# A change to a kernel

A Trainium2 kernel in raw Bass. Each change is traced through the code before it is run; then its result is given, and at the end why.

## The inputs

From the reference program:

~~~python
D_MODEL = 1024
BATCH = 1
SEQ = 256
DEPTH = 1
D_MIX = D_MODEL
D_CONF = D_MIX // 4
D_ATT = D_MIX // 4
D_SC = D_MIX // 4
D_POOL = D_MIX - D_CONF - D_ATT - D_SC
HEAD_DIM = 64
N_ATT_HEADS = D_ATT // HEAD_DIM
CONF_KERNEL = 31
SC_KERNEL = 3
POOL_WINDOWS = (2, 4, 8, 16)
N_POOL_GROUPS = len(POOL_WINDOWS)
POOL_GROUP_DIM = D_POOL // N_POOL_GROUPS
D_FF = 4 * D_MODEL
D_PLE = 256
Q_BLOCK = 128
EPS = 1e-6
SPLITS = (2 * D_CONF, D_ATT, D_ATT, D_ATT, N_ATT_HEADS, D_SC, D_SC, D_SC, D_POOL)
D_IN = sum(SPLITS)
SPLIT_IDX = tuple(int(s) for s in np.cumsum(SPLITS)[:-1])
DEPTH_2 = 2
N_EVEN = (DEPTH_2 + 1) // 2
N_ODD = DEPTH_2 // 2
ROPE_THETA = 10000.0
MLA_HEADS = 8
MLA_Q_LORA = 384
MLA_KV_LORA = 256
MLA_NOPE = 64
MLA_ROPE = 32
MLA_V = 64
DIFF_HEADS = 4
DIFF_HD = 64
DIFF_V = 2 * DIFF_HD
A_IN = MLA_Q_LORA + MLA_KV_LORA + MLA_ROPE + 2 * DIFF_HEADS * 2 * DIFF_HD + DIFF_HEADS * DIFF_V
A_MIX = MLA_HEADS * MLA_V + DIFF_HEADS * DIFF_V
SSM_HEADS = 8
def setup_inputs(seed=0):
    out = dict(first_inputs(seed))
    for name, value in second_inputs(seed + 1).items():
        if name != "x":
            out[name + "_2"] = value
    return out
def setup_inputs(seed=0):
    import zlib
    import numpy as np
    out = dict(_drawn_inputs(seed))
    spreads = {}
    factors = {'b_forget': 8.0,
     'conf_ln_g': 2.872,
     'conf_ln_b': 7.677,
     'pool_scale': 2.773,
     'g_ple_pre': 5.235,
     'a_q_norm_2': 8.0,
     'a_kv_norm_2': 8.0,
     'a_lq1_2': 5.757,
     'a_lk1_2': 200.0,
     'a_subln_2': 9.11,
     's_conv_b_2': 6.762,
     's_d_2': 200.0,
     's_norm_2': 39.65,
     'h_g_norm_2': 72.714,
     'h_lower_bound_2': 8.0,
     'norm_ffn_2': 5.936,
     'a_lq2_2': 5.433,
     'a_lk2_2': 4.901,
     's_dt_bias_2': 8.0,
     's_a_log_2': 8.0}
    for name, (base, spread) in spreads.items():
        noise = np.random.default_rng([zlib.crc32(name.encode()), seed]).standard_normal(out[name].shape)
        drawn = base * np.exp(spread * noise) if base else spread * noise
        out[name] = jnp.asarray(drawn.astype(out[name].dtype))
    for name, factor in factors.items():
        out[name] = (out[name] * factor).astype(out[name].dtype)
    return out
~~~

## The kernel

This version passes the check below. Parts that the changes do not touch are left out, as marked.

~~~python
from contextlib import ExitStack
import numpy as np
import concourse.bass as bass
from concourse import mybir
ALU = mybir.AluOpType
ACT = mybir.ActivationFunctionType
F32 = mybir.dt.float32
F32R = mybir.dt.float32r
BF16 = mybir.dt.bfloat16
I32 = mybir.dt.int32
AX = mybir.AxisListType.X
EPS = 1e-6
# ... lines 13 to 58 left out
    def up(self, name, *step):
        s, by = STEPS_OF.get(name, name), 16 if name.startswith("dma") else 1
        n = self.now.get(s, 0) + by
        self.now[s] = n
        assert self.value.setdefault((name, step), n) == n, (name, step)
        return self.semaphore(s), by
    def at(self, name, *step):
        return self.semaphore(STEPS_OF.get(name, name)), self.value[name, step] if self.filled else 1
# ... lines 67 to 74 left out
HALF = (slice(0, 512), slice(512, 1024))
def tokens(tb):
    return slice(128 * tb, 128 * tb + 128)
def program(nc, D, out):
    with ExitStack() as ctx:
# ... lines 80 to 87 left out
        up, at = tally.up, tally.at
        ps = [ctx.enter_context(nc.psum_tensor(f"ps{i}", [128, 512], F32)) for i in range(8)]
# ... lines 90 to 95 left out
        xf = sb("xf", [128, 8, 256])
        xhl = sb("xhl", [128, 8, 2, 256], F32R)
        xh, xl = (xhl[:, :, i, :] for i in range(2))
# ... lines 99 to 154 left out
        sc.at = 9088
# ... lines 156 to 226 left out
        S = {}
# ... lines 228 to 260 left out
        def halves_ready(i):
            return at("dve_lo", i)
# ... lines 263 to 276 left out
        ACC = {1: ((6, 0), (7, 2)), 2: ((6, 0), (3, 1)), 3: ((7, 2), (3, 1)), 4: ((4, 2), (7, 3)), 5: ((7, 1), (0, 2)),
# ... lines 278 to 303 left out
        def tensor(e):
            def mm(o, a, b, start, stop):
                return e.matmul(o, a, b, start=start, stop=stop, skip_group_check=True)
# ... lines 307 to 312 left out
            def weight(i):
                return [y.rearrange("p (k n) -> p k n", k=slots[i][1]) for y in (high_of(i), low_of(i))]
            def feat(i, o, between=None):
                wH, wL = weight(i)
                kt, nt = slots[i][1], slots[i][2] // 128
                e.wait_ge(*at("act_high", i))
                for t in range(nt):
# ... lines 320 to 323 left out
                    if t == 0:
                        e.wait_ge(*halves_ready(i))
# ... lines 326 to 329 left out
                d.then_inc(*up("pe_slot", i))
            def feat_parts(i, banks):
                wH, wL = weight(i)
                kt = slots[i][1]
                e.wait_ge(*at("act_high", i))
                for t in range(2):
# ... lines 336 to 338 left out
                    if t == 0:
                        e.wait_ge(*halves_ready(i))
                    for k in range(kt):
                        d = mm(ps[banks[t]][:, 0:256], wL[:, k, c], xh[:, k, :], False, k == kt - 1)
                d.then_inc(*up("pe_slot", i))
            def tok(i, outs, tb, k0=0, first=True, final=True, x=(xh, xl), x_low=None, free=()):
                wH, wL = weight(i)
                kt, s = slots[i][1], tokens(tb)
                if tb == 0:
                    e.wait_ge(*at("act_high", i))
# ... lines 349 to 358 left out
                if tb == 0:
                    e.wait_ge(*halves_ready(i))
# ... lines 361 to 363 left out
                if tb == 1:
                    d.then_inc(*up("pe_slot", i))
                return d
            def tok_pair(i, bank, tb, early=False, x_low=None, between=(None, None), singly=False):
# ... lines 368 to 371 left out
                if tb == 0:
                    e.wait_ge(*at("act_high", i))
                if early:
                    for j in (i, i + 1):
                        if j > i:
                            e.wait_ge(*at("act_high", j))
                        for k in range(8):
                            mm(o[:, place(i, j)], xh[:, k, s], weight(j)[0][:, k, :], j == i and k == 0, False)
                else:
                    if tb == 0:
                        e.wait_ge(*at("act_high", i + 1))
# ... lines 383 to 390 left out
                if singly:
                    e.wait_ge(*halves_ready(i))
                    for j in (i, i + 1):
                        for k in range(8):
                            if j > i and k in (0, 4):
                                e.wait_ge(*(halves_ready(j) if k else at("dve_lo_half", j)))
# ... lines 397 to 402 left out
                if tb == 0:
                    e.wait_ge(*halves_ready(i))
                    e.wait_ge(*halves_ready(i + 1))
                for k in range(8 - tb):
                    d = mm(both, xh[:, k, s], wL[:, k, :, :], False, k == 7)
                if tb == 1:
                    for j in (i, i + 1):
                        d = mm(o[:, place(i, j)], xh[:, 7, s], weight(j)[1][:, 7, :], False, True)
                        d.then_inc(*up("pe_slot", j))
# ... lines 412 to 421 left out
            def project(n, sl, i, tb, order, x_low=None, free=()):
                tok(sl[i], sums(n, tb), tb, 2 * i, i == order[0], False, x_low=x_low, free=free)
            def project_half(n, sl, i, tb, half, x_low=None, between=None):
                s, c, o = tokens(tb), HALF[half], ps[ACC[n][tb][half]][:, :]
                wH, wL = weight(sl[i])
                if (tb, half) == (0, 0):
                    e.wait_ge(*at("act_high", sl[i]))
                for k in range(2):
                    mm(o, xh[:, 2 * i + k, s], wH[:, k, c], False, False)
                if x_low:
                    e.wait_ge(*x_low)
                for k in range(2):
                    mm(o, xl[:, 2 * i + k, s], wH[:, k, c], False, False)
                if between:
                    between()
                if (tb, half) == (0, 0):
                    e.wait_ge(*halves_ready(sl[i]))
                for k in range(2):
                    d = mm(o, xh[:, 2 * i + k, s], wL[:, k, c], False, k == 1)
                d.then_inc(*(up("pe_slot", sl[i]) if (tb, half) == (1, 1) else up("pe_sums", n, tb, half)))
            def project_end(n, sl, tb, half, order, x_low=None, between=None):
                s, c, o = tokens(tb), HALF[half], ps[ACC[n][tb][half]][:, :]
                for i in order[2:]:
                    wH, wL = weight(sl[i])
                    if (tb, half) == (0, 0):
                        e.wait_ge(*at("act_high", sl[i]))
                    for x in (xh, xl):
                        if x is xl and i == order[2] and x_low:
# ... lines 450 to 452 left out
                        if between and i == order[2] and x is xh:
                            between()
                    if (n, i, tb) == (6, order[3], 0):
                        e.wait_ge(*(halves_ready(sl[i]) if half else at("dve_lo_half", sl[i])))
                    elif (tb, half) == (0, 0):
                        e.wait_ge(*halves_ready(sl[i]))
                    for k in range(2):
                        d = mm(o, xh[:, 2 * i + k, s], wL[:, k, c], False, i == order[3] and k == 1)
                    if (tb, half) == (1, 1):
                        d.then_inc(*up("pe_slot", sl[i]))
# ... lines 463 to 471 left out
            def first_mixer():
# ... lines 473 to 483 left out
                wH, wL = weight(S["a"])
                for n, (w, x) in enumerate(((wH, xh), (wH, xl), (wL, xh))):
                    for t in range(2):
                        if n == 0:
                            e.wait_ge(*(at("act_high", 0) if t else at("pool_first_high")))
                        elif n == 2:
                            e.wait_ge(*(halves_ready(S["a"]) if t else at("dve_first_low")))
# ... lines 491 to 495 left out
                d.then_inc(*up("pe_slot", S["a"]))
                feat(S["b"], ps[5])
                for n, (w, x) in enumerate(((wfr[0], xh), (wfr[0], xl), (wfr[1], xh))):
# ... lines 499 to 569 left out
                forget_turn(0)
                forget_turn(1)
                feat(S["sb"], ps[3])
                sl, order = S["out"], (3, 2, 1, 0)
                e.wait_ge(*at("act_forget_turned", 1))
                forget_logits(3)
                e.wait_ge(*at("dve_forget_max", 2, 1))
                forget_mix(0)
                e.wait_ge(*at("dve_forget_max", 1, 1))
# ... lines 579 to 615 stand in the diff
                project_half(1, sl, 0, 1, 0)
                norm_turn(1, 0)
                project_half(1, sl, 0, 1, 1)
            def ffn(l):
                ups, down, n, gated = UP[l], DOWN[l], len(DOWN[l]), l != "ff"
                head, s = HEADS[l], NORM[l]
                def head_pair(tb, c):
                    turning = lambda: norm_turn(s, 1)
                    d = tok_pair(ups[c][0] if gated else ups[2 * c][0], HEAD[l][tb][c], tb, (tb, c) == (0, 0),
# ... lines 625 to 637 left out
                def down_block(j, tb, halves=(0, 1)):
                    x = [y[:, j % 3, :].rearrange("p (k n) -> p k n", k=2) for y in (fh, fl)]
                    tok(down[j], [(ps[ACC[s_next][tb][c]][:, :], HALF[c]) for c in halves], tb, 0, j == 0, False, x)
                def down_end(tb, half):
                    for j in range(n - 3, n):
                        wH, wL = weight(down[j])
                        if (tb, half) == (0, 0):
                            e.wait_ge(*halves_ready(down[j]))
                            e.wait_ge(*at("dve_hidden_low", l, j))
                        for k in range(2):
                            c = slice(256 * k + 128 * tb, 256 * k + 128 * tb + 128)
                            d = mm3(ps[ACC[s_next][tb][half]][:, :], fh[:, j % 3, c], fl[:, j % 3, c], wH[:, k, HALF[half]],
                                    wL[:, k, HALF[half]], False, j == n - 1 and k == 1)
                        if (tb, half) == (1, 1):
                            d.then_inc(*up("pe_slot", down[j]))
                    if (tb, half) != (1, 1):
                        d.then_inc(*up("pe_sums", s_next, tb, half))
                def down_end_blocks():
                    for j in range(n - 3, n):
                        wH, wL = weight(down[j])
                        for half in range(2):
                            for k in range(2):
# ... lines 660 to 662 left out
                                d = mm3(ps[ACC[s_next][1][half]][:, :], fh[:, j % 3, c], fl[:, j % 3, c], wH[:, k, HALF[half]],
                                        wL[:, k, HALF[half]], False, j == n - 1 and k == 1)
                            if (j, half) == (n - 1, 0):
                                d.then_inc(*up("pe_sums", s_next, 1, 0))
                        d.then_inc(*up("pe_slot", down[j]))
# ... lines 668 to 725 left out
            def gate():
                bank, order = ((4, 5), (6, 0)), (0, 1, 2, 3)
                e.wait_ge(*at("dve_p_low"))
                d = tok(S["proj"], [(ps[bank[0][c]][:, :], HALF[c]) for c in range(2)], 0, x=phl)
                d.then_inc(*up("pe_proj"))
                norm_turn(2, 0)
                tok(S["proj"], [(ps[bank[1][c]][:, :], HALF[c]) for c in range(2)], 1, x=phl)
                e.wait_ge(*at("act_xh", 2, 0, 1))
                project(3, S["gate"], order[0], 0, order, free=(at("dve_xl", 2, 0, 0), at("dve_xl", 2, 0, 1)))
                for i in order[1:3]:
                    project(3, S["gate"], i, 0, order)
# ... lines 737 to 741 left out
                for i in order[:3]:
                    project(3, S["gate"], i, 1, order, at("dve_xl", 2, 1, 1) if i == order[0] else None)
# ... lines 744 to 760 left out
            def differential(tb, name, i, part):
                j, s, o = S[name][i], tokens(tb), ps[{"dq": (7, 2), "dk": (3, 1)}[name][tb]]
                w = weight(j)[part == 2]
                if tb == 0 and part == 0:
                    e.wait_ge(*at("act_high", j))
                elif tb == 0 and part == 2:
                    e.wait_ge(*halves_ready(j))
                for k in range(4):
                    d = mm(o[:, :], (xl if part == 1 else xh)[:, 4 * i + k, s], w[:, k, :], i == part == 0 and k == 0,
                           i == 1 and part == 2 and k == 3)
                if part == 2:
                    if tb == 1:
                        d.then_inc(*up("pe_slot", j))
# ... lines 774 to 800 left out
            def attention():
# ... lines 802 to 940 left out
                sl, order = S["aout"], (2, 3, 0, 1)
# ... lines 942 to 959 left out
            def recurrent():
# ... lines 961 to 1100 left out
                sl, order = S["sout"], (0, 1, 2, 3)
                e.wait_ge(*at("act_silu", 1))
                e.wait_ge(*at("act_part_high", 6, 0, 0))
# ... lines 1104 to 1106 left out
                e.wait_ge(*at("act_part_high", 6, 0, 1))
                project(6, sl, 0, 1, order, at("dve_mix3_low", 0, 1))
                e.wait_ge(*at("act_part_high", 6, 1, 0))
# ... lines 1110 to 1123 left out
        def scalar(e):
# ... lines 1125 to 1133 left out
            def highs(upto):
                while high[0] <= min(upto, len(slots) - 1):
                    i = high[0]
                    e.wait_ge(*at(f"dma_raw{i % NRAW}", i))
                    if i >= NW:
                        e.wait_ge(*at("pe_slot", i - NW))
                    e.activation(high_of(i), raw_of(i), ACT.Copy).then_inc(*up("act_high", i))
                    high[0] += 1
            def norm_high(n, tb):
                for c in range(2):
# ... lines 1144 to 1149 left out
                    e.activation(xh[:, 4 * c:4 * c + 4, tokens(tb)], x, ACT.Copy).then_inc(*up("act_xh", n, tb, c))
            def part_high(t0, t1, tb, step):
                e.activation(xh[:, t0:t1, tokens(tb)], xf[:, t0:t1, tokens(tb)], ACT.Copy).then_inc(*up("act_part_high", *step))
            def norm_squares(n, tb):
                for c in range(2):
# ... lines 1155 to 1158 left out
                    square(("norm", n, tb, c), h[:, tb, HALF[c]], st[:, 3 * tb + c:3 * tb + c + 1], 1.0 / 32)
            def post_squares(n, tb):
                for c in range(2):
                    if n < 3:
                        e.wait_ge(*sums_ready(n, tb, c))
                        src = ps[ACC[n][tb][c]][:, :]
                    else:
                        e.wait_ge(*at("dve_embed", tb, c))
                        src = e0[:, tb, HALF[c]]
# ... lines 1168 to 1188 left out
            def first_mixer():
# ... lines 1190 to 1192 left out
                e.activation(hs[:, 1, HALF[0]], h[:, 1, HALF[0]], ACT.Identity, scale=st[:, 5:6]).then_inc(*up("act_hs", 0))
# ... lines 1194 to 1197 left out
                e.activation(y, x, ACT.Copy).then_inc(*up("act_high", 0))
# ... lines 1199 to 1202 left out
                e.activation(wfz[0], wfg, ACT.Copy).then_inc(*up("act_forget_high"))
# ... lines 1204 to 1206 left out
                for i, (o, c) in enumerate(((idb, C_ID), (mtb, C_MT))):
                    e.activation(o[:, :], C(c), ACT.Copy).then_inc(*up("act_masks", i))
                e.wait_ge(*at("pe_slot", S["b"]))
# ... lines 1210 to 1219 left out
                e.wait_ge(*at("pe_slot", S["q"]))
                for i in range(2):
                    r = slice(64 * i, 64 * i + 64)
                    e.activation(qm.rearrange("p (t i) n -> p t i n", i=2)[r, :, i, :],
                                 ps[7][r, :].rearrange("p (t n) -> p t n", t=2), ACT.Copy, scale=0.125).then_inc(*up("act_q", i))
                taps(10, 12)
                e.wait_ge(*at("pe_slot", S["k"]))
                for i in range(2):
                    r = slice(64 * i, 64 * i + 64)
                    e.activation(kx.rearrange("p (t i) n -> p t i n", i=2)[r, :, i, :],
                                 ps[0][r, :].rearrange("p (t n) -> p t n", t=2), ACT.Copy).then_inc(*up("act_k", i))
                highs(7)
                e.wait_ge(*at("pe_slot", S["p"]))
                for tb in range(2):
                    d = e.activation(vs[:, tb, :], ps[1 + tb][:, place(S["v"], S["v"])], ACT.Copy)
                d.then_inc(*up("act_v"))
                taps(12, 14)
                e.wait_ge(*at("pe_slot", S["p"]))
                for tb in range(2):
                    d = e.activation(pv[:, tb, :], ps[1 + tb][:, place(S["v"], S["p"])], ACT.Copy)
# ... lines 1240 to 1242 left out
                e.wait_ge(*at("pe_slot", S["h"]))
                e.activation(hsb, ps[3][:, :], ACT.Copy).then_inc(*up("act_short_h"))
                highs(9)
                for t in range(2):
                    e.wait_ge(*at("pe_band", t))
                    for i in range(2):
                        r = slice(64 * i, 64 * i + 64)
                        e.activation(dT[r, t, :], ps[(5, 4)[t]][r, 256 * i:256 * i + 256], ACT.Copy).then_inc(
# ... lines 1251 to 1257 left out
                def forget_turned(i):
# ... lines 1259 to 1261 left out
                    e.activation(PTf[:, i % 3, :], ps[(4, 5, 5, 4)[i]][:, 0:384], ACT.Copy).then_inc(*up("act_forget_turned", i))
                def forget_out(i):
                    r = slice(64 * (i % 2), 64 * (i % 2) + 64)
                    e.wait_ge(*at("pe_forget_mixed", i))
                    e.activation(xf[r, 2 + i // 2, :], ps[(1, 3, 5, 1)[i]][r, 0:256], ACT.Copy).then_inc(
# ... lines 1267 to 1279 left out
                for t in range(2):
                    e.activation(xf[:, 6 + t, :], ps[2][:, 256 * t:256 * t + 256], ACT.Identity, scale=P("pool_scale", t)).then_inc(
# ... lines 1282 to 1289 left out
                e.wait_ge(*at("pe_slot", S["sb"]))
                e.wait_ge(*at("act_pool_out", 1))
                for tb in range(2):
                    part_high(6, 8, tb, (1, 3, tb))
# ... lines 1294 to 1297 left out
                for tb in range(2):
                    part_high(4, 6, tb, (1, 2, tb))
# ... lines 1300 to 1304 left out
                forget_turned(2)
                forget_turned(3)
                e.wait_ge(*at("dve_conf_normed"))
                for t in range(2):
                    e.activation(csq[:, t, :], cacc[:, t, :], ACT.Silu, scale=P("ln_g", t), bias=P("ln_b", t)).then_inc(
                        *up("act_conf_silu", t))
                forget_out(2)
                forget_out(3)
                e.wait_ge(*at("act_forget_out", 3))
# ... lines 1314 to 1324 stand in the diff
                highs(UP["ff"][1][0])
                norm_high(1, 0)
                highs(UP["ff"][2][0])
                post_squares(1, 1)
                highs(UP["ff"][3][0])
                norm_squares(1, 1)
            def ffn(l):
                ups, down, n, gated = UP[l], DOWN[l], len(DOWN[l]), l != "ff"
                head, s = HEADS[l], NORM[l]
                def head_block(tb):
                    e.wait_ge(*(at("pe_slot", ups[head - 1][-1]) if tb else at("pe_head", l)))
# ... lines 1336 to 1341 left out
                def head_turned(tb, t0, m, b):
                    e.wait_ge(*at("pe_head_turned", l, tb, t0))
                    e.activation(f6[:, t0 % 6:t0 % 6 + m, tokens(tb)], ps[b][:, 0:128 * m].rearrange("p (k n) -> p k n", k=m),
                                 ACT.Copy).then_inc(*up("act_head_high", l, tb, t0))
# ... lines 1346 to 1359 left out
                else:
# ... lines 1361 to 1364 left out
                    e.wait_ge(*at("pe_slot", down[0]))
                    head_turned(0, 6, 2, 7)
                    head_turned(1, 6, 2, 2)
                for j in range(head, n):
# ... lines 1369 to 1376 left out
                    if j >= 3:
                        e.wait_ge(*at("pe_slot", down[j - 3]))
                    e.activation(fh[:, j % 3, :], fb[:, j % 2, :], ACT.Copy).then_inc(*up("act_hidden_high", l, j))
                    if l == "ff" and j == n - 4:
                        e.wait_ge(*at("dma_pT"))
                        e.activation(phl[0][:, :, :], pT, ACT.Copy).then_inc(*up("act_p_high"))
                highs(down[n - 1] + 1)
            def gate():
                def embed(tb):
                    e.wait_ge(*(at("pe_slot", S["proj"]) if tb else at("pe_proj")))
                    for c in range(2):
                        e.activation(e0[:, tb, HALF[c]], ps[((4, 5), (6, 0))[tb][c]][:, :], ACT.Copy).then_inc(
                            *up("act_embed", tb, c))
                def sigmoids(tb):
                    for c in range(2):
                        e.wait_ge(*sums_ready(3, tb, c))
                        e.activation(sgm[:, tb, HALF[c]], ps[ACC[3][tb][c]][:, :], ACT.Sigmoid).then_inc(*up("act_gate", tb, c))
# ... lines 1394 to 1414 left out
            def attention():
# ... lines 1416 to 1418 left out
                for j in range(2):
                    for tb in range(2):
                        s, v = tokens(tb), ps[((3, 7), (1, 2))[j][tb]][:, :].rearrange("p (k n) -> p k n", k=4)
                        e.wait_ge(*at("pe_roped", j, tb))
                        if j == 0:
                            for i in range(2):
                                r = slice(64 * i, 64 * i + 64)
                                e.activation(dqm.rearrange("p (k i) n -> p k i n", i=2)[r, :, i, s], v[r], ACT.Copy,
                                             scale=0.125).then_inc(*up("act_dq", tb, i))
                        else:
                            e.activation(dkT[:, :, s], v, ACT.Copy).then_inc(*up("act_dk", tb))
# ... lines 1430 to 1432 left out
                e.wait_ge(*at("pe_slot", S["lat"][3]))
                for tb in range(2):
                    for c in range(2):
                        e.activation(lat[:, tb, 336 * c:336 * c + 336], ps[((4, 5), (6, 0))[tb][c]][:, 0:336], ACT.Copy).then_inc(
# ... lines 1437 to 1447 left out
                def map_turned(i):
# ... lines 1449 to 1457 left out
                    e.activation(o, ps[TURN_BANK[i]][:, 0:384], ACT.Copy).then_inc(*up("act_map_turned", i))
                def map_out(i):
# ... lines 1460 to 1467 left out
                    elif i % 2:
                        e.activation(xh[:, (i - 8) // 2, :], o[:, 0:256], ACT.Copy).then_inc(*up("act_mix_high", (i - 8) // 2))
                def map_back(i):
                    e.wait_ge(*at("pe_back", i))
                    e.activation(xh[:, 4 + i // 2, :], ps[BACK_BANK][:, 0:256], ACT.Identity, scale=P("subln")).then_inc(
# ... lines 1473 to 1475 left out
                e.wait_ge(*at("pe_slot", S["dv"][0]))
                for tb in range(2):
                    e.wait_ge(*at("dve_latent_x", tb, 0))
                    part_high(0, 3, tb, ("latent", 0, tb))
                tick(1, do)
                e.wait_ge(*at("pe_slot", S["dv"][1]))
                for tb in range(2):
                    e.activation(dvs[:, tb, :], ps[(3, 1)[tb]][:, :], ACT.Copy).then_inc(*up("act_dv", tb))
# ... lines 1484 to 1489 left out
                for i in range(2):
                    e.wait_ge(*at("pe_slot", S["uq"][i]))
                    e.wait_ge(*at("pe_latent_turned", 1, 1))
                    e.wait_ge(*at("dve_rope_read", "k", 1))
                    for tb in range(2):
                        v = ps[((7, 5), (6, 3))[tb][i]][:, 0:384].rearrange("p (a b) -> p a b", a=4)
                        o = qf[:, tb, 384 * i:384 * i + 384].rearrange("p (a b) -> p a b", a=4)
                        e.activation(o[:, :, 0:64], v[:, :, 0:64], ACT.Copy).then_inc(*up("act_q_latent", i, tb))
# ... lines 1498 to 1500 left out
                e.wait_ge(*at("pe_slot", S["ukv"]))
                for tb in range(2):
                    kv = kf[:, tb, :].rearrange("p (a b) -> p a b", a=8)
                    e.activation(kv[:, :, 0:64], ps[(7, 6)[tb]][:, :].rearrange("p (a b) -> p a b", a=8), ACT.Copy).then_inc(
# ... lines 1505 to 1507 left out
                    e.activation(vm[:, tb, :, :].rearrange("p j (b n) -> p j b n", b=3)[:, :, 0:3:2, :],
                                 ps[(4, 5)[tb]][:, :].rearrange("p (j b n) -> p j b n", j=4, b=2), ACT.Copy).then_inc(
                        *up("act_v_latent", tb))
                tick(6, do)
                for c in range(2):
                    for j, o in enumerate((qT, kT2)):
                        for tb in range(2):
                            e.wait_ge(*at("pe_qk_turned", j, tb, c))
                            e.activation(o[0:96, 4 * c:4 * c + 4, tokens(tb)],
                                         ps[((0, 7), (4, 6))[tb][j]][0:96, :].rearrange("p (k n) -> p k n", k=4),
                                         ACT.Copy, scale=1.0 if j else 96.0 ** -0.5).then_inc(*up("act_qk_turned", j, tb, c))
# ... lines 1519 to 1542 left out
            def recurrent():
# ... lines 1544 to 1549 left out
                e.activation(wdt_h[:, 0:64], wdt, ACT.Copy).then_inc(*up("act_dt_high"))
                def z_silu(tb):
                    e.wait_ge(*(at("pe_slot", S["z"][1]) if tb else at("pe_wide", "z")))
                    e.activation(sz[:, tb, :], ps[(3, 4)[tb]][:, :], ACT.Silu).then_inc(*up("act_z", tb))
                def hi_copy(tb):
                    e.wait_ge(*(at("pe_slot", S["hi"][1]) if tb else at("pe_wide", "hi")))
                    e.activation(hiv[:, tb, :], ps[(7, 1)[tb]][:, :], ACT.Copy).then_inc(*up("act_hi", tb))
# ... lines 1557 to 1566 left out
                for i in range(2):
                    v = ps[3 + i][:, :].rearrange("p (t n) -> p t n", t=2)
                    e.wait_ge(*at("pe_slot", S["hf"][i]))
# ... lines 1570 to 1578 left out
                for i in range(4):
                    e.wait_ge(*at("pe_slot", S["xbc"][i]))
                    e.activation(xf[:, 2 * i:2 * i + 2, :], ps[XBC_BANK[i]][:, :].rearrange("p (t n) -> p t n", t=2),
                                 ACT.Copy).then_inc(*up("act_xbc", i))
                    highs(S["xbc"][i] + 4)
                    if i == 1:
                        e.wait_ge(*at("pool_seg_rest"))
                        for n, x in enumerate((middle, rest)):
                            e.activation(T3[32 + 32 * n:40 + 32 * n, :], x[R, :], ACT.Copy).then_inc(*up("act_seg_rows", n))
# ... lines 1588 to 1590 left out
                def queries(i):
                    e.wait_ge(*at("pe_slot", S["hq"][i]))
# ... lines 1593 to 1606 left out
                for tb in range(2):
                    e.wait_ge(*at("pe_xs", tb))
                    e.activation(xs[:, tb, :], ps[(7, 1)[tb]][:, :], ACT.Copy).then_inc(*up("act_xs", tb))
# ... lines 1610 to 1617 left out
                e.activation(ST2, ps[7][:, :].rearrange("p (h n) -> p h n", h=4), ACT.Copy).then_inc(*up("act_between"))
# ... lines 1619 to 1650 left out
                for tb in range(2):
                    e.wait_ge(*(at("pe_slot", S["hg"][1]) if tb else at("pe_hg")))
# ... lines 1653 to 1682 left out
            for tb in range(2):
# ... lines 1684 to 1686 left out
                e.activation(hs[:, tb, HALF[1]], hs[:, tb, HALF[1]], ACT.Identity, scale=st[:, 3 * tb + 2:3 * tb + 3]).then_inc(
                    *up("act_out", tb))
                e.wait_ge(*at("act_out", tb))
                e.dma_start(out[tokens(tb), HALF[1]], hs[:, tb, HALF[1]]).then_inc(*up("dma_out_1", tb))
        def vector(e):
            low = [0]
            def lows(upto):
                while low[0] <= min(upto, len(slots) - 1):
                    i = low[0]
                    e.wait_ge(*at("act_high", i))
                    e.tensor_tensor(low_of(i), raw_of(i), high_of(i).bitcast(F32), ALU.subtract).then_inc(*up("dve_lo", i))
                    low[0] += 1
            def low_half(i, half, columns=False):
                n = slots[i][1] * slots[i][2] // 2
                assert i == low[0]
                if half == 0:
                    e.wait_ge(*at("act_high", i))
# ... lines 1704 to 1742 left out
            def norm_low(n, tb):
                for c in range(2):
# ... lines 1745 to 1747 left out
                    e.tensor_tensor(xl[:, t, s], x, xh[:, t, s].bitcast(F32), ALU.subtract).then_inc(*up("dve_xl", n, tb, c))
            def post_rows(n, tb, between=None):
                if n == 3:
                    for c in range(2):
                        e.wait_ge(*at("act_gate", tb, c))
                        e.tensor_tensor(e0[:, tb, HALF[c]], e0[:, tb, HALF[c]], sgm[:, tb, HALF[c]], ALU.mult).then_inc(
# ... lines 1754 to 1762 left out
                for c in range(2):
                    x = e0[:, tb, HALF[c]] if n == 3 else ps[ACC[n][tb][c]][:, :]
                    e.tensor_tensor(hs[:, tb, HALF[c]], x, ROW[n][:, HALF[c]], ALU.mult).then_inc(*up("dve_post", n, tb, c))
                e.wait_ge(*at("pool_rstd", "post", n, tb))
                for c in range(2):
                    e.wait_ge(*at("dve_post", n, tb, c))
                    e.scalar_tensor_tensor(h[:, tb, HALF[c]], hs[:, tb, HALF[c]], r, h[:, tb, HALF[c]], ALU.mult,
                                           ALU.add).then_inc(*up("dve_h", n, tb, c))
            def residual(n, tb):
                for c in range(2):
                    e.wait_ge(*sums_ready(n, tb, c))
                    e.tensor_tensor(h[:, tb, HALF[c]], h[:, tb, HALF[c]], ps[ACC[n][tb][c]][:, :], ALU.add).then_inc(
                        *up("dve_h", n, tb, c))
            def softplus(who, x, a, u, w, l, between=None):
# ... lines 1777 to 1781 left out
                e.tensor_tensor(a, u, a, ALU.subtract).then_inc(*up("dve_softplus", who, "lost"))
# ... lines 1783 to 1797 left out
            def first_mixer():
# ... lines 1799 to 1826 left out
                def taps_sum():
                    e.wait_ge(*at("dve_tap", TAPS - 1))
                    e.tensor_tensor(cacc[:, 0, :], cacc[:, 0, :], codd, ALU.add).then_inc(*up("dve_tap", TAPS))
# ... lines 1830 to 1833 left out
                e.tensor_scalar(hs[:, 1, HALF[1]], h[:, 1, HALF[1]], st[:, 5:6], None, ALU.mult).then_inc(*up("dve_hs", 0, 1, 1))
# ... lines 1835 to 1837 left out
                for t in range(2):
                    x, y, z = (z.rearrange("p (k n) -> p k n", k=8)[:, :, 128 * t:128 * t + 128]
                               for z in (raw_of(0), high_of(0), low_of(0)))
                    e.wait_ge(*(at("act_high", 0) if t else at("pool_first_high")))
                    e.tensor_tensor(z, x, y.bitcast(F32), ALU.subtract).then_inc(*(up("dve_lo", 0) if t else up("dve_first_low")))
# ... lines 1843 to 1846 left out
                e.tensor_tensor(wfz[1], wfg, wfz[0].bitcast(F32), ALU.subtract).then_inc(*up("dve_forget_low"))
# ... lines 1848 to 1887 left out
                def mix_low(i):
                    t0 = {3: 6, 2: 4, 0: 0, 1: 2}[i]
                    for tb in range(2):
                        e.wait_ge(*at("act_part_high", 1, i, tb))
                        low_part(t0, t0 + 2, tb).then_inc(*up("dve_mix_low", i, tb))
# ... lines 1893 to 1905 left out
                lows(9)
                e.wait_ge(*at("act_short_h"))
                e.wait_ge(*at("pe_slot", S["c"]))
                e.tensor_tensor(cpad[:, :, 2:258], ps[0][:, :].rearrange("p (t n) -> p t n", t=2),
                                hsb.rearrange("p (t n) -> p t n", t=2), ALU.mult).then_inc(*up("dve_short_in"))
                taps(19, 21, 26, 28)
                forget_max(2)
                taps(21, 25, 28, TAPS)
                own_sum()
# ... lines 1915 to 1924 stand in the diff
                e.wait_ge(*at("pe_slot", S["sb"]))
                e.wait_ge(*at("dve_short_tap", 1, 2))
                e.tensor_tensor(xf[:, 4:6, :], ps[3][:, :].rearrange("p (t n) -> p t n", t=2), scv, ALU.mult).then_inc(
                    *up("dve_short_out"))
                forget_max(3)
                e.wait_ge(*at("pe_conf_mean"))
                e.tensor_tensor(cacc, cacc, ps[4][:, 0:256].unsqueeze(1).to_broadcast([128, 2, 256]), ALU.subtract).then_inc(
                    *up("dve_conf_centred"))
                e.wait_ge(*at("dve_conf_centred"))
                e.tensor_tensor(csq, cacc, cacc, ALU.mult).then_inc(*up("dve_conf_square"))
                forget_inverse(3)
                mix_low(2)
                lows(10)
                e.wait_ge(*at("act_conf_std"))
                e.reciprocal(sg[:, 0:256], sg[:, 0:256]).then_inc(*up("dve_conf_rstd"))
                e.wait_ge(*at("dve_conf_rstd"))
                e.tensor_tensor(cacc, cacc, sg[:, 0:256].unsqueeze(1).to_broadcast([128, 2, 256]), ALU.mult).then_inc(
                    *up("dve_conf_normed"))
# ... lines 1943 to 1949 stand in the diff
                norm_low(1, 0)
                lows(UP["ff"][1][0])
                post_rows(1, 1)
                lows(UP["ff"][2][0])
                norm_rows(1, 1)
                for half in range(2):
                    low_half(UP["ff"][3][0], half)
            def ffn(l):
# ... lines 1958 to 1973 left out
                def head_turned(tb, t0, m, b):
                    s = tokens(tb)
                    e.wait_ge(*at("act_head_high", l, tb, t0))
                    e.tensor_tensor(l6[:, t0 % 6:t0 % 6 + m, s], ps[b][:, 0:128 * m].rearrange("p (k n) -> p k n", k=m),
                                    f6[:, t0 % 6:t0 % 6 + m, s].bitcast(F32), ALU.subtract).then_inc(
                        *up("dve_head_low", l, tb, t0))
                def add_parts(j, which, x, banks):
                    e.wait_ge(*at("pe_slot", ups[j][which]))
# ... lines 1982 to 2006 left out
                for j in range(head, n):
# ... lines 2008 to 2026 left out
                    e.tensor_tensor(fl[:, j % 3, :], fb[:, j % 2, :], fh[:, j % 3, :].bitcast(F32), ALU.subtract).then_inc(
                        *up("dve_hidden_low", l, j))
                    if l == "ff" and j == n - 4:
                        e.wait_ge(*at("act_p_high"))
                        e.tensor_tensor(phl[1][:, :, :], pT, phl[0][:, :, :].bitcast(F32), ALU.subtract).then_inc(
# ... lines 2032 to 2056 left out
            def attention():
                ropes = []
                def rope(key, dst, src, tb, nh, half, a):
# ... lines 2060 to 2072 left out
                    e.tensor_tensor(dst[:, :, 0:half], u[0], u[1], ALU.subtract)
# ... lines 2074 to 2076 left out
                for tb in range(2):
                    for j, n in enumerate(("dq", "dk")):
                        e.wait_ge(*(at("pe_slot", S[n][1]) if tb else at("pe_wide", n)))
# ... lines 2080 to 2103 left out
                def lambda_weights():
                    e.wait_ge(*at("act_lambda"))
                    e.tensor_tensor(st[:, 52:53], st[:, 50:51], st[:, 51:52], ALU.subtract).then_inc(
# ... lines 2107 to 2158 left out
                def back_low(i):
                    j = 4 + i // 2
                    e.wait_ge(*at("act_mix_high", j))
                    e.scalar_tensor_tensor(xl[:, j, :], ps[BACK_BANK][:, 0:256], P("subln"), xh[:, j, :].bitcast(F32),
                                           ALU.mult, ALU.subtract).then_inc(*up("dve_mix2_low", j))
                def latent_low(i):
                    j = (i - 8) // 2
                    if i % 2:
                        e.wait_ge(*at("act_mix_high", j))
                        e.tensor_tensor(xl[:, j, :], ps[MIX_BANK[i]][:, 0:256], xh[:, j, :].bitcast(F32), ALU.subtract).then_inc(
# ... lines 2169 to 2177 left out
                for tb in range(2):
                    e.wait_ge(*at("act_part_high", "latent", 0, tb))
# ... lines 2180 to 2187 left out
                for tb in range(2):
                    e.wait_ge(*at("act_part_high", "latent", 1, tb))
# ... lines 2190 to 2223 left out
            def between():
                e.tensor_tensor(st[:, 12:16], P("lb1", 0, 4), P("lb0", 0, 4), ALU.subtract).then_inc(*up("dve_bound"))
# ... lines 2226 to 2234 left out
            def recurrent():
# ... lines 2236 to 2238 left out
                e.tensor_tensor(wdt_l[:, 0:64], wdt, wdt_h[:, 0:64].bitcast(F32), ALU.subtract).then_inc(*up("dve_dt_low"))
# ... lines 2240 to 2460 left out
        def gpsimd(e):
# ... lines 2462 to 2556 left out
            def part(n):
                m = 128 if n == 0 else LEVELS[n - 1]
                g3, d3 = (x.rearrange("p (b m) -> p b m", m=2 * m) for x in (G.rearrange("p a b -> p (a b)"), Dd[:, n % 3, :]))
                ref = g3[:, :, m - 1:m].to_broadcast([128, 1024 // (2 * m), m])
                if n >= 3:
                    e.wait_ge(*at("dve_weighed", n - 2))
                e.tensor_tensor(d3[:, :, 0:m], ref, g3[:, :, 0:m], ALU.subtract)
                e.tensor_tensor(d3[:, :, m:2 * m], g3[:, :, m:2 * m], ref, ALU.subtract).then_inc(*up("pool_parted", n))
# ... lines 2565 to 2624 left out
    for dim, at in ((32, 0), (64, 32)):
        inv = (f(1) / np.power(f(10000.0), np.arange(0, dim, 2, dtype=f) / f(dim))).astype(f)
        ang = (pos[:, None] * inv[None, :]).astype(f)
        for tb in range(2):
# ... lines 2629 to 2696 left out
~~~

## The check

Each version is built for the chip and then run in the instruction-level simulator with its race detector on. The run must end, and the outputs must be finite and agree with the reference within bounds. A version can fail by a data race, a semaphore race, a deadlock, NaN or inf, wrong values, a read of memory that it has not written, or a refusal by the build. The simulator fills memory that was never written with NaN and refuses most reads of bytes that still belong to an earlier tile.

## Change 1, to the kernel above

~~~diff
--- before.py
+++ after.py
@@ -579,37 +579,44 @@
                 e.wait_ge(*at("dve_short_in"))
                 e.wait_ge(*at("act_part_high", 1, 3, 0))
                 project(1, sl, 3, 0, order, at("dve_mix_low", 3, 0))
+                def part(i, tb, x, w, first=False):
+                    for c in range(2):
+                        for k in range(2):
+                            d = mm(ps[ACC[1][tb][c]][:, :], x[:, 2 * i + k, tokens(tb)], weight(sl[i])[w][:, k, HALF[c]],
+                                   first and k == 0, False)
+                    return d
+                e.wait_ge(*at("dve_mix_low", 3, 1))
+                part(3, 1, xh, 0, True)
+                part(3, 1, xl, 0)
                 conformer_mean()
-                e.wait_ge(*at("dve_mix_low", 3, 1))
-                project(1, sl, 3, 1, order)
+                part(3, 1, xh, 1).then_inc(*up("pe_slot", sl[3]))
                 e.wait_ge(*at("dve_short_out"))
                 forget_mix(1)
+                e.wait_ge(*at("act_part_high", 1, 2, 0))
+                e.wait_ge(*at("act_high", sl[2]))
+                part(2, 0, xh, 0)
                 conformer_variance()
                 e.wait_ge(*at("dve_forget_max", 3, 1))
                 forget_turn(2)
+                e.wait_ge(*at("act_part_high", 1, 2, 1))
+                part(2, 1, xh, 0)
+                e.wait_ge(*at("dve_mix_low", 2, 0))
+                part(2, 0, xl, 0)
                 forget_turn(3)
-                e.wait_ge(*at("act_part_high", 1, 2, 0))
-                project(1, sl, 2, 0, order, at("dve_mix_low", 2, 0))
+                e.wait_ge(*at("dve_mix_low", 2, 1))
+                part(2, 1, xl, 0)
+                e.wait_ge(*halves_ready(sl[2]))
+                part(2, 0, xh, 1)
                 forget_mix(2)
                 e.wait_ge(*at("act_conf_std"))
                 forget_mix(3)
-                for c in range(2):
-                    for k in range(2):
-                        mm(ps[ACC[1][1][c]][:, :], xh[:, 4 + k, tokens(1)], weight(sl[2])[0][:, k, HALF[c]], False, False)
                 conformer_out()
+                part(2, 1, xh, 1).then_inc(*up("pe_slot", sl[2]))
                 e.wait_ge(*at("act_part_high", 1, 1, 0))
                 project(1, sl, 1, 0, order, at("dve_mix_low", 1, 0))
                 e.wait_ge(*at("act_part_high", 1, 0, 0))
                 for half in range(2):
                     project_half(1, sl, 0, 0, half, at("dve_mix_low", 0, 0))
-                e.wait_ge(*at("dve_mix_low", 2, 1))
-                for c in range(2):
-                    for k in range(2):
-                        mm(ps[ACC[1][1][c]][:, :], xl[:, 4 + k, tokens(1)], weight(sl[2])[0][:, k, HALF[c]], False, False)
-                for c in range(2):
-                    for k in range(2):
-                        d = mm(ps[ACC[1][1][c]][:, :], xh[:, 4 + k, tokens(1)], weight(sl[2])[1][:, k, HALF[c]], False, False)
-                d.then_inc(*up("pe_slot", sl[2]))
                 e.wait_ge(*at("dve_mix_low", 1, 1))
                 project(1, sl, 1, 1, order)
                 e.wait_ge(*at("dve_mix_low", 0, 1))
@@ -1314,11 +1321,9 @@
                 for tb in range(2):
                     part_high(2, 4, tb, (1, 1, tb))
                 e.wait_ge(*at("pe_conf_out"))
-                e.activation(xf[:, 0:2, :], ps[3][:, :].rearrange("p (t n) -> p t n", t=2), ACT.Copy).then_inc(
-                    *up("act_conf_out"))
-                e.wait_ge(*at("act_conf_out"))
-                for tb in range(2):
-                    part_high(0, 2, tb, (1, 0, tb))
+                for tb in range(2):
+                    e.activation(xh[:, 0:2, tokens(tb)], ps[3][:, :].rearrange("p (t n) -> p t n", t=2)[:, :, tokens(tb)],
+                                 ACT.Copy).then_inc(*up("act_part_high", 1, 0, tb))
                 highs(13)
                 post_squares(1, 0)
                 norm_squares(1, 0)
@@ -1915,10 +1920,9 @@
                 forget_inverse(2)
                 mix_low(3)
                 taps(25, TAPS)
+                taps_sum()
                 for k in (1, 2):
                     for t in range(2):
-                        if (k, t) == (1, 1):
-                            taps_sum()
                         e.wait_ge(*(at("act_short_tap", t) if k == 1 else at("dve_short_tap", t, k - 1)))
                         e.scalar_tensor_tensor(scv[:, t, :], cpad[:, t, k:k + 256], P("sc", 3 * t + k), scv[:, t, :], ALU.mult,
                                                ALU.add).then_inc(*up("dve_short_tap", t, k))
@@ -1943,7 +1947,11 @@
                 lows(11)
                 mix_low(1)
                 lows(12)
-                mix_low(0)
+                e.wait_ge(*at("act_part_high", 1, 0, 1))
+                for tb in range(2):
+                    s = tokens(tb)
+                    e.tensor_tensor(xl[:, 0:2, s], ps[3][:, :].rearrange("p (t n) -> p t n", t=2)[:, :, s],
+                                    xh[:, 0:2, s].bitcast(F32), ALU.subtract).then_inc(*up("dve_mix_low", 0, tb))
                 lows(13)
                 post_rows(1, 0)
                 norm_rows(1, 0)
~~~

### Trace

1. Hunks in order.
- Tensor: adds `part(i, tb, x, w, first)`. `project(1, sl, 3, 1)` and `project(1, sl, 2, 0)` become single parts, as do the loose slice-2 token-block-1 loops, and they are interleaved with the conformer and forget work. Banks are `ACC[1]` = (6, 0) and (7, 2). The names waited on or raised in the changed lines are `pe_slot`, `dve_mix_low`, `act_part_high`, `act_high` and `dve_lo`.
- Scalar: the copy of `ps[3]` to `xf[:, 0:2]` and its `act_conf_out` go. `ps[3]` is copied straight to `xh[:, 0:2]` per token block, raising `act_part_high (1, 0, tb)`.
- Vector: `taps_sum()` moves ahead of the short taps (`cacc`, `codd`, `dve_tap`).
- Vector: `mix_low(0)` becomes `xl[:, 0:2] = ps[3] - xh`, after `act_part_high (1, 0, 1)`.

2. Are all products still formed exactly once? Slice 3, block 1 has `part(3, 1, xh, 0, True)`, `part(3, 1, xl, 0)` and `part(3, 1, xh, 1)`, that is xh·wH, xl·wH and xh·wL. Slice 2, block 0 has xh/0, xl/0 and xh/1. Slice 2, block 1 has the same three. Inside `part`, c=0,k=0 uses `x[:, 2i]`, the first weight row and bank 7 for block 1. The last trip, c=1,k=1, uses `x[:, 2i+1]`, the second row and bank 2. No term is missing or doubled. The stationary operand is 128 wide, the moving one 512, and the output is one bank, so the shapes fit.

3. Start flags. `first and k == 0` is true once for bank 7 (c=0) and once for bank 2 (c=1), both in the first part of slice 3. No later part passes `first`. The Trainium skill's PSUM page says a first matmul clears the written-bits of its whole bank in the quadrants it writes. Each bank holds one 512-column group here, so nothing else is cleared. Blocks (6, 0) are opened by `project(1, sl, 3, 0, order, ...)` with `i == order[0]`. That precedes every `part(2, 0, ...)`.

4. Can banks 7 and 2 be opened earlier than before? The old code opened them after `conformer_mean()`, the new code before it. Bank 2 was last read visibly by scalar's `xf[:, 6 + t, :]` copies. `act_pool_out 1` is waited before `part_high(6, 8, tb, (1, 3, tb))`, vector's `mix_low(3)` waits for that, and tensor waits for `dve_mix_low 3, 1`. The bank 2 read is therefore closed. The visible reader of bank 7 is the `qm` copy, early in scalar's queue before that same part. The mean lands in `ps[4]` by the vector's subtraction. Between `mix_low(3)` and the old sum vector ran `taps` and the first short tap, SBUF work on `cacc`, `codd`, `cpad` and `scv` as far as printed. The old wait inside the mean protected no printed reader of 7 or 2.

5. Operand readiness.
- xl of slice 3 block 1 is behind `dve_mix_low 3, 1`; vector raised it after `act_part_high 1, 3, 1`, so xh is covered too.
- `weight(sl[3])[1]` is covered because `project(..., 3, 0, ...)` goes through `tok` with tb=0, which waits on `halves_ready(i)`.
- Slice 2 high weights are behind `act_high sl[2]`; xh blocks 0 and 1 are behind `act_part_high 1, 2, 0` and `1, 2, 1`; xl is behind `dve_mix_low 2, 0` and `2, 1`.
- `part(2, 0, xh, 1)` follows `halves_ready(sl[2])`, as does `part(2, 1, xh, 1)`.

6. Does `pe_slot` release a buffer too soon? For `sl[3]` it rides the last matmul of the last part on that slot. For `sl[2]` it rides `part(2, 1, xh, 1)`, after block 0 finished. The skill's TensorE page says matmuls complete in program order, so an increment on the last one covers the earlier ones. Slot completion order stays 3, 2, 1, 0. `sl[2]` now increments before the `pe_sums` of `project_half(1, sl, 0, 0, half)`. `up` records values in issue order and `at` reads those, so even a shared semaphore gets consistent targets.

7. Do the earlier tensor waits form a cycle? Vector runs `mix_low(3)`, `taps`, `taps_sum`, the short taps, `dve_short_out`, `forget_max(3)`, the wait on `pe_conf_mean`, square, `forget_inverse(3)`, `mix_low(2)`, `lows(10)`, then the wait on `act_conf_std`.
- Tensor waits for `dve_mix_low 3, 1` before the mean. Vector reaches that without `pe_conf_mean`.
- Tensor waits for `dve_mix_low 2, 0` before `forget_turn(3)`. Vector needs the mean (issued), `forget_inverse(3)` and `act_part_high 1, 2`. Scalar's `part_high(4, 6, ...)` stands before `forget_turned(2)` and `forget_turned(3)`, so it does not need turn 3.
- Tensor waits for `halves_ready(sl[2])` before `forget_mix(2)`. Old tensor already needed it in `project(1, sl, 2, 0)` ahead of `forget_mix(2)`. Vector's `lows(10)` precedes its wait on `act_conf_std`, so the standard deviation is not in that chain.

8. The tighter case is `act_high sl[2]` and `act_part_high 1, 2, 0` before `conformer_variance()`. Could scalar wait for the variance first? The part high is printed before lines 1300 to 1304, and no printed scalar line raises `act_conf_std` earlier. The `act_high` conversion must stand before `forget_out(2)`, since old tensor needed it before `forget_mix(2)`. No `highs` is printed from `forget_turned(2)` to there, so it sits at or before line 1304. Whether it precedes the scalar wait on the variance is left out. Printed lines show no cycle, but this point remains open.

9. Scalar hunk. `e.wait_ge(*at("pe_conf_out"))` precedes both reads of `ps[3]`. The writer of `xh[:, 0:2, tokens(tb)]` is the engine that wrote it before, at the same place. Earlier tensor reads of xh precede `conformer_out()`, so `pe_conf_out` orders them. The source is fp32 PSUM at [128, 2, 128] and the output is an SBUF view of equal shape, legal for ScalarE. The values match the old copy through `xf`. No printed line waits on `act_conf_out` besides the removed one; left-out lines are not judged.

10. Vector on `ps[3]`. It waits for `act_part_high 1, 0, 1`, the second of two scalar reads in one queue. Both scalar accesses to bank 3 have then completed, and through them `pe_conf_out`. The PSUM page warns that two engines reading one bank and quadrant together also collide; this wait separates them. The operands are one PSUM input and one SBUF input, within the one-PSUM-tensor limit. Scalar next reads banks 6 and 0 in `post_squares(1, 0)`.

11. Who next writes bank 3 while vector reads it? After `conformer_out()` tensor writes 6, 0, 7 and 2. It waits `dve_mix_low(1, 0, ...)`-style for slice 0 block 0 inside `project_half`, then `dve_mix_low 0, 1` before the block-1 halves and `norm_turn(1, 0)`. Both vector reads are finished before any further bank. `xl[:, 0:2]` readers are older tensor work, ordered by `pe_conf_out` through scalar. The name in step 11 is more exactly `at("dve_mix_low", 0, 0)`.

12. `taps_sum()` waits for `dve_tap, TAPS - 1` itself, directly after `taps(25, TAPS)`. The short taps touch `scv` and `cpad`, not `cacc` or `codd`, and each keeps its own wait. The move only advances the mean.

13. Weighing. The riskiest new access is vector's read of `ps[3]`. `e.wait_ge(*at("act_part_high", 1, 0, 1))` closes it against scalar, and tensor's wait on `dve_mix_low 0, 1` closes it against reuse. The residual risks are a cycle through the unseen place of `highs(10)` and a left-out wait on `act_conf_out`. No printed line supports either, so the forecast is a pass.

Verdict before the run: it passes the check (chance of passing: 82 in 100).

### Result

The version passed the check. It also gave the right result on a Trainium2 chip.

## Why change 1 passed

A near version failed with a data race:

~~~text
PsumBankConflict: PSUM bank conflict (core 0): DVE READ(ps3) and the earlier Activation READ(ps3) both use PSUM bank 3, partitions 0-31, and nothing orders them: the earlier instruction is Activation instruction #99 and engine DVE is only synchronized with Activation instructions through #98.
Prior Instruction I-6211 : ACT Activation out=[dt.float32r@xhl_set+128:[[4096, 128], [512, 2], [1, 128]]] in=[dt.float32@ps3_set+128:[[512, 128], [256, 2], [1, 128]], 0, 1, 0] func=ActivationFunctionType.Copy  update:S[act_part_high]++1
[cut]
~~~

From that version to this one:

~~~diff
--- before.py
+++ after.py
@@ -1948,7 +1948,7 @@
                 mix_low(1)
                 lows(12)
+                e.wait_ge(*at("act_part_high", 1, 0, 1))
                 for tb in range(2):
                     s = tokens(tb)
-                    e.wait_ge(*at("act_part_high", 1, 0, tb))
                     e.tensor_tensor(xl[:, 0:2, s], ps[3][:, :].rearrange("p (t n) -> p t n", t=2)[:, :, s],
                                     xh[:, 0:2, s].bitcast(F32), ALU.subtract).then_inc(*up("dve_mix_low", 0, tb))
~~~

The change makes bank 3 the direct source for two engines. Scalar copies `ps[3]` into `xh[:, 0:2, tokens(tb)]` in two instructions, one per token block, and vector then subtracts from the same `ps[3]`. Both token blocks lie in one bank on all 128 partitions, so vector's read for block 0 could meet scalar's read for block 1 although the columns differ.

`e.wait_ge(*at("act_part_high", 1, 0, 1))` before vector's loop prevents this. It is met only when scalar's second copy has completed, so both scalar reads are over before either vector read begins.

The near version waited inside the loop with `e.wait_ge(*at("act_part_high", 1, 0, tb))`. At tb = 0 that covered only the first copy. The message names the earlier instruction as I-6211, whose input is `ps3_set+128`, the block 1 copy. It is Activation instruction #99, while DVE was synchronized only through #98. That fits vector's block 0 read beside scalar's block 1 read.

The rule comes from the message and from the Trainium skill's PSUM page: two engines reading one bank and quadrant at once collide, reads against reads included.

The trace in hindsight. The forecast was right. Step 10 decided it: it named the read-read collision on bank 3 and the wait that separates the engines. Step 11 holds for the printed lines: the wait on `dve_mix_low 0, 0` covers only vector's first read, but until the wait on `dve_mix_low 0, 1`, which covers the second, the printed tensor code writes only banks 6, 0, 7 and 2. Its closing sentence, on "The name in step 11", replaces the wrong name `dve_mix_low(1, 0, ...)` given earlier in that step. Steps 4, 8 and 9 rested partly on left-out lines: readers of banks 7 and 2, the place of `highs(10)`, and any other wait on `act_conf_out`. The pass settles these for the simulator, and the chip run gave the right result.

To carry over. When a change makes two engines read one PSUM bank and quadrant directly, check that the second engine waits for the first engine's last read of that bank and quadrant, since disjoint columns do not separate them.
